# A change to a kernel

A Trainium2 kernel in raw Bass. Each change is traced through the code before it is run; then its result is given, and at the end why.

## The inputs

From the reference program:

~~~python
D_MODEL = 1024
BATCH = 1
SEQ = 2048
DEPTH = 1
DEC_BATCH = 8
DEC_SEQ = 1
PAST_LEN = 16384
PAGE_SIZE = 128
D_MIX = D_MODEL
W_A = D_MIX // 2
W_B = D_MIX - W_A
CHUNK = 128
H_A = 4
P_A = W_A // H_A
GROUP_B = 16
G_B = W_B // GROUP_B
N_STATE = 64
D_IN = 2 * W_A + W_B
N_EXPERTS = 16
N_EXPERT_GROUPS = 4
EXPERTS_PER_GROUP = N_EXPERTS // N_EXPERT_GROUPS
TOP_K = 2
D_FF_EXPERT = D_MODEL // 4
DEEPNORM_ALPHA = (2 * DEPTH) ** 0.25
DEEPNORM_BETA = (8 * DEPTH) ** -0.25
LN_EPS = 1e-5
DT_MIN = 1e-3
DT_MAX = 1e-1
kernel_name = "hymba_gmlp_s5_sharedrouter_moe_step"
~~~

The reference program's inputs, by name, type and shape:

~~~text
x_prompt: float32 [1, 2048, 1024]
x_sample: float32 [8, 1, 1024]
state_ssm_re: float32 [1, 8, 32, 64]
state_ssm_im: float32 [1, 8, 32, 64]
w_in: float32 [1, 1024, 1536]
w_out: float32 [1, 1024, 1024]
ln_v_g: float32 [1, 512]
ln_v_b: float32 [1, 512]
w_s: float32 [1, 4, 128, 128]
b_s: float32 [1, 4, 128]
ssm_a_re: float32 [1, 32, 64]
ssm_a_im: float32 [1, 32, 64]
ssm_log_dt: float32 [1, 32]
ssm_b_re: float32 [1, 32, 64, 16]
ssm_b_im: float32 [1, 32, 64, 16]
ssm_c_re: float32 [1, 32, 16, 64]
ssm_c_im: float32 [1, 32, 16, 64]
ssm_d: float32 [1, 32, 16]
w_glu: float32 [1, 32, 16, 16]
b_glu: float32 [1, 32, 16]
ln1_g: float32 [1, 1024]
ln1_b: float32 [1, 1024]
ln2_g: float32 [1, 1024]
ln2_b: float32 [1, 1024]
w_router: float32 [1024, 16]
router_bias: float32 [16]
w_gate: float32 [1, 16, 1024, 256]
w_up: float32 [1, 16, 1024, 256]
w_down: float32 [1, 16, 256, 1024]
~~~

## The kernel

This version passes the check below. Parts that the changes do not touch are left out, as marked.

~~~python
from contextlib import ExitStack, contextmanager
import concourse.bass as bass
from concourse import mybir
P = 128
F32 = mybir.dt.float32
I32 = mybir.dt.int32
F32R = mybir.dt.float32r
HIGH = -4096
PARTS = ((0, 0), (0, 1), (1, 0))
U32 = mybir.dt.uint32
ACT = mybir.ActivationFunctionType
ALU = mybir.AluOpType
AX = mybir.AxisListType.X
D = 1024
KD = D // P
SEQ = 2048
NS = 8
WA = 512
FT = WA // P
HA = 4
G, Q, N = 32, 16, 64
PAIRS = G // 2
L = 16
# ... lines 24 to 28 left out
CH = SEQ // P
E = 16
EG = 4
FF = 256
# ... lines 33 to 35 left out
ROUND = 12582912.0
PI_IN = 3.1415925
class Place:
    END = 229344
    def __init__(self, nc, at):
        self.nc, self.at = nc, at
    def __call__(self, name, shape, dt=F32):
        size = 4
        for n in shape[1:]:
            size *= n
        assert self.at + size <= self.END, f"{name} ends at {self.at + size}"
        tensor = self.nc.alloc_sbuf_tensor_at(name, shape, dt, offset=self.at)
        self.at += -(-size // 32) * 32
        return tensor
class Chain:
    def __init__(self, engine, sem):
        self.engine, self.sem, self.n, self.base = engine, sem, 0, None
    def value(self):
        return self.n if self.base is None else self.base + self.n
    def __call__(self, instruction):
        instruction.then_inc(self.sem, 1)
        self.n += 1
        self.engine.wait_ge(self.sem, self.value())
    def mark(self, instruction):
        instruction.then_inc(self.sem, 1)
        self.n += 1
    def settle(self):
        self.engine.wait_ge(self.sem, self.value())
    def enter(self, i, per):
        self.before, self.per = self.n, per
        self.base, self.n = i * per + self.before, 0
    def leave(self, times):
        assert self.n == self.per, f"{self.n} steps an iteration, not {self.per}"
        self.base, self.n = None, self.before + times * self.per
def hybrid_step(nc, a, o):
    ctx = ExitStack()
    with ctx, nc.allow_non_contiguous_dma(reason="small parameters are laid out by state"):
        KB = 1024
        keep = Place(nc, 17408)
        def sb(name, shape, dt=F32, where=keep):
            return where(name, shape, dt)
        held = []
        def phase_sem(name):
            held.append(nc.alloc_semaphore(name))
            return held[-1]
        def sems(names):
            return [phase_sem(n) for n in names.split()]
# ... lines 83 to 89 left out
        def dram(name, shape, dt=F32):
            return nc.dram_tensor(name, shape, dt).ap()
        u_dram = dram("u_blocks", [WA, L, K])
        us_dram = dram("u_sample", [NS, WA])
        sq_dram = dram("sq_mats", [PAIRS, P, 2, 4 * P])
        k_dram = dram("k_lags", [(L + HALF - 1) * Q, WA])
# ... lines 96 to 102 stand in the diff
        acc_dram = dram("acc_rows", [SEQ + NS + 2 * P, D])
        ident = sb("ident", [P, P])
        ya_at = keep.at
# ... lines 106 to 108 left out
        early_at = keep.at
# ... lines 110 to 112 left out
        cb_at = keep.at
# ... lines 114 to 124 left out
        base = keep.at
# ... lines 126 to 155 left out
        with phase() as ph:
# ... lines 157 to 205 left out
            def _(sp):
# ... lines 207 to 287 left out
            def _(gp):
                gp.memset(ident[:], 0.0).then_inc(id_zero, 1)
                gp.wait_ge(id_zero, 1)
                gp.affine_select(out=ident[:], in_=ident[:], compare_op=ALU.not_equal, fill=1.0, base=0,
                                 pattern=[[-1, P]], channel_multiplier=1).then_inc(id_ready, 1)
# ... lines 293 to 304 left out
                gp.affine_select(out=d_row[:], in_=d_row[:], compare_op=ALU.is_equal, fill=0.0, base=Q - P,
                                 pattern=[[0, G], [-1, Q]], channel_multiplier=1).then_inc(d_masked, 1)
# ... lines 307 to 311 left out
                def q_pair(pair, b):
                    sh = [P, L, Q]
# ... lines 314 to 340 left out
            def _(act):
# ... lines 342 to 413 left out
                def low(c):
                    i = c // 2
                    for h in range(2):
                        part = (slice(None), i % 2, slice(4 * h, 4 * h + 4), slice(c % 2 * P, (c % 2 + 1) * P))
                        dve.wait_ge(x_hi_set, 2 * c + h + 1)
                        v.tensor_tensor(xt[1][part], tp[h][:, :].rearrange("p (k n) -> p k n", k=4),
                                        xt[0][part].bitcast(F32), ALU.subtract).then_inc(x_lo_set, 1)
# ... lines 421 to 725 left out
        with phase() as ph:
# ... lines 727 to 748 left out
            TB = K // 8
# ... lines 750 to 833 left out
                def root(c, b):
                    gp.wait_ge(var_set, c + 1)
                    gp.tensor_tensor(rs[:, b, 1:2], rs[:, b, 0:1], half_n[:], ALU.pow).then_inc(rstd_set, 1)
# ... lines 837 to 865 left out
            def _(dve):
# ... lines 867 to 903 left out
                STEPS = 4 + K.bit_length() - 1
# ... lines 905 to 923 left out
                def gate_tile(c, b):
# ... lines 925 to 927 left out
                    for h in range(HA):
                        part = v.scalar_tensor_tensor(gt[:, b % 2, h * P:(h + 1) * P], pg[b % 2][:, h, :], g_col[:, h:h + 1],
# ... lines 930 to 1032 left out
        with phase() as ph:
# ... lines 1034 to 1051 left out
            ts = sb("ts", [P, 4, PAIRS, NS], where=ps_)
# ... lines 1053 to 1072 left out
            ptr = [ph.enter_context(nc.psum_tensor(f"p_turn{i}", [P, 4, P], F32)) for i in range(2)]
# ... lines 1074 to 1144 left out
            def _(act):
# ... lines 1146 to 1191 left out
            def _(dve):
# ... lines 1193 to 1247 left out
                def carried():
# ... lines 1249 to 1254 left out
                    sh = [P, PAIRS, NS]
# ... lines 1256 to 1288 left out
            def _(pe):
# ... lines 1290 to 1304 left out
                def outputs(pair, slot, first):
# ... lines 1306 to 1315 left out
                    for r in range(2):
                        for g in range(2):
                            rows = slice(g * N, (g + 1) * N)
# ... lines 1319 to 1349 left out
                def carried_in():
                    pe.wait_ge(h0_in, 32)
                    flat = ptr[1][:, :, :].rearrange("p a b -> p (a b)")
# ... lines 1353 to 1401 left out
        TILES = CH + 1
        BIG = 1e30
        ROWS = SEQ + NS
        NT = (2 * ROWS + E * (P - 1)) // P
        GS = 4
        NT += -NT % GS
        late = Place(nc, base + 153 * KB)
        scores = sb("scores", [P, TILES, E], where=late)
        GU = 2 * KD * FF
# ... lines 1411 to 1424 stand in the diff
            z = sb("z", [P, 2, D], where=pt)
            x1 = sb("x1", [P, 2, D], where=pt)
            ax1 = sb("ax1", [P, 2, D], where=pt)
# ... lines 1428 to 1434 left out
            ag = sb("ag1", [P, 2, 2], where=pt)
            rs = sb("rs1", [P, 2, 2], where=pt)
# ... lines 1437 to 1444 stand in the diff
            SEL = 6
            w4, w16_, rb = (sb(n, [P, k], where=tmp_s) for n, k in (("w4", EG), ("w16r", E), ("rb", E)))
            s_bi, s_m1, s_mid = (sb(n, [P, SEL, E], where=tmp_s) for n in ("s_bi", "s_m1", "s_mid"))
            s_p6 = sb("s_p6", [P, SEL, EG, 6], where=tmp_s)
# ... lines 1449 to 1457 stand in the diff
            ptr = [ph.enter_context(nc.psum_tensor(f"p_x1t{i}", [P, 4, P], F32)) for i in range(2)]
# ... lines 1459 to 1467 stand in the diff
            wd_high, wd_low = sems("d_wd_high d_wd_low")
            FIRST_D = AUNITS + BUNITS + CUNITS + GUNITS
# ... lines 1470 to 1480 left out
            def high_of(t):
                return yb_r[:, t] if t >= 0 else cb_high[:]
# ... lines 1483 to 1488 stand in the diff
                return (y[:, bass.ds(p - 1, 1)].rearrange("p o f n -> p (o f) n") for y in (ya, yb))
            block = ph.enter_context(nc.Block())
            @block.sync
            def _(sp):
# ... lines 1493 to 1495 left out
                for dst, name in ((g1_row, "ln1_g"), (b1_row, "ln1_b")):
                    sp.dma_start(dst[:], bass.AP(tensor=a[name].tensor, offset=0, ap=[[0, P], [1, D]])).then_inc(row_in, 16)
                sp.dma_start(w_r[:, :, 0:E], a["w_router"].rearrange("(k p) e -> p k e", p=P)).then_inc(wr_in, 16)
                def rows_in(p, b):
                    sp.wait_ge(x1_set, p + 1)
                    sp.dma_start(z[:, b, :], a["x_prompt"][0, bass.ds(p * P + P, P), :]).then_inc(z_in[b], 16)
# ... lines 1502 to 1512 stand in the diff
                stores(1, 1)
                for n in range(2):
                    rows = slice(SEQ + NS + n * P, SEQ + NS + n * P + P)
                    sp.dma_start(acc_dram[rows, :], ax1[:, 1, :]).then_inc(ax1_stored[1], 16)
                def units_in(p):
                    sp.wait_ge(mix_low, p * 2 + 2)
# ... lines 1519 to 1528 left out
                for p in range(2, CH + 1):
# ... lines 1530 to 1532 left out
                    if p < CH - 1:
                        rows_in(p, p % 2)
# ... lines 1535 to 1540 stand in the diff
                    sp.wait_ge(s[0], (CH // 2 + 1) * 16)
                sp.wait_ge(x1_stored[1], CH // 2 * 16)
                sp.wait_ge(ax1_stored[1], (CH // 2 + 2) * 16)
            @block.gpsimd
            def _(gp):
                def low(c, b, n=P):
                    for h, src in enumerate(mixer(c)):
                        part = slice(h * FT, (h + 1) * FT)
                        gp.wait_ge(mix_high, c * 2 + h + 1)
                        gp.tensor_tensor(mixt[1][:, b, part, 0:n], src, mixt[0][:, b, part, 0:n].bitcast(F32),
                                         ALU.subtract).then_inc(mix_low, 1)
                def root(c, b, n=P):
                    gp.wait_ge(var_set, c + 1)
                    gp.tensor_tensor(rs[0:n, b, 1:2], rs[0:n, b, 0:1], neg_half[0:n], ALU.pow).then_inc(rstd_set, 1)
# ... lines 1555 to 1563 left out
                gp.wait_ge(sc_zero, 2)
                gp.affine_select(out=live[:], in_=live[:], compare_op=ALU.is_ge, fill=0.0, base=NS - 1,
                                 pattern=[[0, 1]], channel_multiplier=-1).then_inc(sel_set, 1)
                io = dict(allow_small_or_imprecise_dtypes=True)
                gp.dma_start(rb[:], bass.AP(tensor=a["router_bias"].tensor, offset=0, ap=[[0, P], [1, E]])).then_inc(rb_in, 16)
                gp.iota(w4[:], [[-1, EG]], base=EG, channel_multiplier=0, **io).then_inc(sel_set, 1)
                gp.iota(w16_[:], [[-1, E]], base=E, channel_multiplier=0, **io).then_inc(sel_set, 1)
# ... lines 1571 to 1577 stand in the diff
                root(0, 0, NS)
# ... lines 1579 to 1610 stand in the diff
                    if not first:
                        act.wait_ge(o_prod, c - 1)
                    for h, src in enumerate(mixer(c)):
                        nc.scalar.copy(mixt[0][:, b, h * FT:(h + 1) * FT, 0:n], src).then_inc(mix_high, 1)
# ... lines 1615 to 1673 left out
            def _(dve):
                v = nc.vector
                ch = Chain(dve, ddch)
                def select(lo, n, have, sample=False, rows=P):
                    dve.wait_ge(r_set, have)
                    tt, ts, stt, rd = v.tensor_tensor, v.tensor_scalar, v.scalar_tensor_tensor, v.tensor_reduce
# ... lines 1680 to 1683 left out
                    bi, m1, mid = s_bi[0:rows, 0:n], s_m1[0:rows, 0:n], s_mid[0:rows, 0:n]
                    p6, gs, gq = s_p6[0:rows, 0:n], s_gs[0:rows, 0:n], s_gq[0:rows, 0:n]
                    red, s1, s2 = s_red[0:rows, 0:n], s_s1[0:rows, 0:n], s_s2[0:rows, 0:n]
# ... lines 1687 to 1694 left out
                    def first_max(x, weight, mid, out, k):
                        sh = [rows, n, k]
# ... lines 1697 to 1715 left out
                    if sample:
                        ch.settle()
                        for one in (oh1, oh2):
# ... lines 1719 to 1724 stand in the diff
                    for m in range(2):
                        cols = slice(m * SUP, (m + 1) * SUP)
                        v.scalar_tensor_tensor(z[0:n, b, cols], z[0:n, b, cols], ALPHA, po[b][m][0:n, :], ALU.mult,
                                               ALU.add).then_inc(z_set, 1)
                def norm(c, b, first, half, n=P):
                    dve.wait_ge(z_set, c * 2 + 2)
# ... lines 1731 to 1752 left out
                def units(p):
# ... lines 1754 to 1756 left out
                    for u, t in STEPS_D[p]:
                        v.tensor_tensor(low_of(t), raw_of(t), high_of(t).bitcast(F32), ALU.subtract).then_inc(wd_low, 1)
                dve.wait_ge(row_in, 32)
                residual(0, 0, 0, NS)
                norm(0, 0, True, 0, NS)
                residual(1, 1, 0)
# ... lines 1763 to 1777 stand in the diff
                norm(CH, 0, False, CH // 2)
                turn(CH, 0)
                select(CH + 1 - SEL, SEL, CH + 1, True)
            @block.tensor
            def _(pe):
# ... lines 1783 to 1850 left out
                pe.wait_ge(z_set, CH * 2)
# ... lines 1852 to 1855 left out
                gather_parts(CH, False)
        with phase() as ph:
# ... lines 1858 to 1878 stand in the diff
            spare, nothing = sb("spare_e", [P, 1], where=late), sb("nothing", [P, 1], where=late)
            gi, si = sb("gi", [P, GS], U32, where=late), sb("si", [P, 2], U32, where=late)
# ... lines 1881 to 1883 left out
            sl = sb("sl", [P, 2, FF], where=pt)
            hh = sb("hh", [P, 2, FF], where=pt)
# ... lines 1886 to 1894 stand in the diff
            st2, ag2 = sb("st2", [P, TILES, 2, 6], where=rows), sb("ag2", [P, TILES, 2], where=rows)
            var2, rstd2 = sb("var2", [P, TILES], where=rows), sb("rstd2", [P, TILES], where=rows)
# ... lines 1897 to 1899 left out
            rows = Place(nc, ya_at)
# ... lines 1901 to 1907 left out
            zi_at = base + 53 * KB + 2 * GU * 4
# ... lines 1909 to 1911 left out
            zi_early = sb("zi_early", [P, EARLY, D], where=Place(nc, early_at))
            rows = Place(nc, zi_at)
# ... lines 1914 to 1920 stand in the diff
            pt_xx = ph.enter_context(nc.psum_tensor("p_xt", [P, 2, 4, P], F32))
# ... lines 1922 to 1935 stand in the diff
            added = [phase_sem(f"added{i}") for i in range(2)]
            BY_ACT = 9
# ... lines 1938 to 1956 left out
            def _(sp):
# ... lines 1958 to 1966 left out
                def raw_landed(e):
                    sp.wait_ge(gu_in[e % 2], (e // 2 + 1) * 32)
                    sp.sem_inc(raw_ready, 1)
# ... lines 1970 to 1975 stand in the diff
                    down(e)
                for e in range(2):
# ... lines 1978 to 1997 left out
                sp.wait_ge(te_set, 3)
                real = [sp.value_load(tab_r[0:1, n:n + 1], min_val=16, max_val=NT * 8) for n in range(2)]
                for n in range(2):
                    sp.wait_ge(added[n], real[n])
# ... lines 2002 to 2007 stand in the diff
                for n, c in enumerate(ORDER):
                    if KINDS[n] in "PQ":
                        sp.wait_ge(lifted, 2 * lifts(n))
# ... lines 2011 to 2016 left out
                sp.wait_ge(y_stored, TILES * 16)
            @block.gpsimd
            def _(gp):
                gp.memset(nothing[:], 0.0).then_inc(nothing_set, 1)
                gp.wait_ge(nothing_set, 1)
                def gather(i, b, first):
# ... lines 2023 to 2028 stand in the diff
                    gp.indirect_dma_start(xg[:, b, :], None, x1_dram,
                                          bass.IndirectOffsetOnAxis(ap=gi[:, b:b + 1], axis=0)).then_inc(xg_in[b], 16)
                def add(i, b, first):
                    if first:
                        gp.wait_ge(lists_set, 2)
                    else:
                        gp.wait_ge(added[b], (i - b) * 8)
                    gp.tensor_copy(si[:, b:b + 1], s_idx[:, bass.ds(i, 1)]).then_inc(si_set, 1)
                    gp.wait_ge(si_set, i + 1)
                    gp.wait_ge(yo_act, i + 1)
                    gp.wait_ge(yo_dve, i + 1)
# ... lines 2040 to 2053 stand in the diff
                for b in range(GS):
                    gather(GS + b, b, False)
                    add(b, b % 2, b < 2)
# ... lines 2057 to 2091 left out
            @block.vector
            def _(dve):
                v = nc.vector
# ... lines 2095 to 2141 stand in the diff
                ch(ts(tix[:], tix_row, float(E - 1), None, ALU.min))
                ch(ts(tab[0:1, 1, :], tix[:], 1.0, None, ALU.add))
# ... lines 2144 to 2152 stand in the diff
                for n in range(2):
                    ch(ts(tab_r[:, n:n + 1], te[:, E - 1:E], 1.0 - n, None, ALU.add))
                ch(ts(tab_r[:], tab_r[:], 1, None, ALU.logical_shift_right))
                ch(ts(tab_r[:], tab_r[:], 4, None, ALU.logical_shift_left))
                v.memset(var2[:], 1.0).then_inc(te_set, 1)
                def turn(i, b):
                    for h in range(2):
                        part = slice(h * 4, h * 4 + 4)
                        dve.wait_ge(xt_hi, i * 2 + h + 1)
                        low = tt(xl[:, b, part, :], pt_x[h], xh[:, b, part, :].bitcast(F32), ALU.subtract)
                    low.then_inc(xt_lo, 1)
                def prep(i, slot, cs):
                    for c in cs:
                        at = slice(c * QG, (c + 1) * QG)
                        dve.wait_ge(hi_set, i * 4 + 4 + c + 1)
                        low = tt(wgu[:, slot, 1, at], raw[:, slot, at], wgu[:, slot, 0, at].bitcast(F32), ALU.subtract)
                        low.then_inc(prep_done if c == 3 else low_set, 1)
                def hidden(i, b, first):
# ... lines 2171 to 2177 stand in the diff
                    tt(ht[1][:, b], pt_h[:, :, :], ht[0][:, b].bitcast(F32), ALU.subtract).then_inc(ht_set, 1)
                def result(i, b, first):
# ... lines 2180 to 2182 left out
                    v.tensor_copy(yo[:, b, SUP:D], pd[1][:, :]).then_inc(yo_dve, 1)
                def step(i, b, begun=2, last=False):
# ... lines 2185 to 2243 left out
            def _(act):
# ... lines 2245 to 2273 left out
                def step(i, b, begun=2, last=False):
# ... lines 2275 to 2292 left out
                def result(i, b, first):
                    act.wait_ge(d_prod, i + 2)
                    if not first:
                        act.wait_ge(added[b], (i - b) * 8)
# ... lines 2297 to 2308 stand in the diff
                for i in range(4):
                    step(i, i % 2, i // 2)
# ... lines 2311 to 2359 left out
            @block.tensor
            def _(pe):
# ... lines 2362 to 2388 stand in the diff
                        pe.wait_ge(xt_lo, i)
                    for k in range(KD):
# ... lines 2391 to 2429 left out
                def step(i, g, start=False, last=False):
# ... lines 2431 to 2478 left out
~~~

## The check

Each version is built for the chip and then run in the instruction-level simulator with its race detector on. The run must end, and the outputs must be finite and agree with the reference within bounds. A version can fail by a data race, a semaphore race, a deadlock, NaN or inf, wrong values, a read of memory that it has not written, or a refusal by the build. The simulator fills memory that was never written with NaN and refuses most reads of bytes that still belong to an earlier tile.

## Change 1, to the kernel above

~~~diff
--- before.py
+++ after.py
@@ -96,7 +96,8 @@
         XH = 2 * P
         NH = SEQ // XH
         xt_dram = [dram(f"x_turned_{n}", [NH, P, KD * XH]) for n in ("high", "low")]
-        x1_dram = dram("x1_rows", [SEQ + NS, D])
+        XW = D + E
+        x1_dram = dram("x1_rows", [SEQ + NS, XW])
         wd_dram = [dram(f"w_down_{n}", [E, P, 4 * SUP]) for n in ("high", "low")]
         wd_src = a["w_down"][0].rearrange("e (p k) (h f) -> e p (k h) f", p=P, h=2)
         NUNITS = 4 * E
@@ -1411,14 +1412,17 @@
         QG = GU // 4
         steady = Place(nc, mixs_at)
         i48, i128 = sb("i48", [P, NT], where=steady), sb("i128", [P, P], where=steady)
-        thr, id1, valid = (sb(n, [P, TILES], where=steady) for n in ("thr", "id1", "valid"))
+        id1, xslot = sb("id1", [P, TILES], where=steady), sb("xslot", [1, NT], where=steady)
         padrow, ones_e = sb("padrow", [P, NT], where=steady), sb("ones_e", [P, E], where=steady)
         below = sb("below", [P, P], F32R, where=steady)
         late_ones = Place(nc, base - P * 4 - 32)
         ones2, less = sb("ones2", [P, P], F32R, where=late_ones), sb("less", [2, 1], where=late_ones)
         assert late_ones.at <= base
-        reset = sb("reset", [P, E, TILES], where=steady)
-        ones_f = sb("ones_f", [P, P], where=steady)
+        CHOICES = {6: (0, 4), 10: (4, 4), 13: (8, 3)}
+        LAST = sum(n for _, n in CHOICES.values())
+        comb = sb("comb", [P, TILES, E], where=steady)
+        cum = sb("cum", [P, LAST + 1, E], F32R, where=steady)
+        ones_f = sb("ones_f", [P, P], where=Place(nc, late.at))
         assert steady.at <= mixs_at + 2 * WA * 4
         with phase() as ph:
             pt = Place(nc, base)
@@ -1437,8 +1441,9 @@
             neg_half = sb("neg_half", [P, 1], where=pt)
             assert pt.at <= base + 153 * KB, pt.at - base
             kept = Place(nc, k_lag_at)
-            oh1, oh2 = (sb(n, [P, TILES, E], where=kept) for n in ("oh1", "oh2"))
-            msk = sb("msk", [P, TILES, E], F32R, where=kept)
+            oh12 = sb("oh12", [P, 2, TILES, E], where=kept)
+            oh1, oh2 = oh12[:, 0], oh12[:, 1]
+            msk = sb("msk", [P, TILES + 1, E], F32R, where=kept)
             gate_k = sb("gate_k", [P, 2, TILES], where=kept)
             assert kept.at <= k_lag_at + 2 * WA * 4
             tmp_s = Place(nc, us_at)
@@ -1449,9 +1454,11 @@
             s_gs, s_gq = sb("s_gs", [P, SEL, EG], where=tmp_s), sb("s_gq", [P, SEL, EG], where=tmp_s)
             s_red, s_s1, s_s2 = (sb(n, [P, SEL], where=tmp_s) for n in ("s_red", "s_s1", "s_s2"))
             live = sb("live", [P, 1], where=tmp_s)
+            part_k = sb("part_k", [P, 2, SEL, E], where=Place(nc, early_at))
+            assert 2 * SEL * E * 4 <= cb_at - early_at
             RG = P // 4
             w_r = sb("w_r", [P, KD, RG], where=tmp_s)
-            late_d = Place(nc, late.at)
+            late_d = Place(nc, late.at + P * 4)
             rq, fold = sb("rq", [P, P], where=late_d), sb("fold", [P, E], where=late_d)
             assert tmp_s.at <= base - P * 4 - 32
             po = [[ph.enter_context(nc.psum_tensor(f"p_out{i}{n}", [P, SUP], F32)) for n in range(2)] for i in range(2)]
@@ -1459,9 +1466,9 @@
             prt = ph.enter_context(nc.psum_tensor("p_router", [P, E], F32))
             prq = ph.enter_context(nc.psum_tensor("p_parts", [P, P], F32))
             (row_in, wr_in, half_set, mix_high, mix_low, o_prod, z_set, var_set, rstd_set, x1_set, ax1_set, x1_turned, x1t_act,
-             x1t_dve, r_prod, r_set, sc_zero, ddch, rb_in, sel_set, consts, wo_high, wo_low, rq_prod, rq_set, fold_set) = sems("""row1_in wr_in half_set mix_high mix_low o_prod z_set var1_set
+             x1t_dve, r_prod, r_set, sc_zero, ddch, rb_in, sel_set, consts, wo_high, wo_low, rq_prod, rq_set, fold_set, chosen, comb_set, dgch) = sems("""row1_in wr_in half_set mix_high mix_low o_prod z_set var1_set
              rstd1_set x1_set ax1_set x1_turned x1t_act x1t_dve r_prod r_set sc_zero ddch
-             rb_in sel_set consts wo_high wo_low rq_prod rq_set fold_set""")
+             rb_in sel_set consts wo_high wo_low rq_prod rq_set fold_set chosen comb_set dgch""")
             z_in = [phase_sem(f"z_in{i}") for i in range(2)]
             x1_stored = [phase_sem(f"x1_stored{i}") for i in range(2)]
             wd_ld, wd_st = ([phase_sem(f"d_wd_{k}{i}") for i in range(2)] for k in ("in", "stored"))
@@ -1483,6 +1490,14 @@
             def landed(p, of, each):
                 return sum(len(u) for q, u in STEPS_D.items() if q <= p and (q - p) % of == 0) * each
             ax1_stored = [phase_sem(f"ax1_stored{i}") for i in range(2)]
+            comb_stored = phase_sem("comb_stored")
+            def combine(gp, ch, lo, n):
+                at = slice(lo, lo + n)
+                for k, one in enumerate((oh1, oh2)):
+                    ch.mark(gp.tensor_tensor(part_k[:, k, 0:n], one[:, at, :], gate_k[:, k, at].unsqueeze(2).broadcast_to([P, n, E]), ALU.mult))
+                ch.settle()
+                by_rank = comb[:, at, :].rearrange("p t (j g) -> p t g j", g=EG)
+                return gp.tensor_tensor(by_rank, *(part_k[:, k, 0:n].rearrange("p t (g j) -> p t g j", g=EG) for k in range(2)), ALU.add)
             def mixer(p):
                 if isinstance(p, int) and p == 0:
                     return mixs_t[:, 0:FT, :], mixs_t[:, FT:KD, :]
@@ -1502,11 +1517,11 @@
                 def stores(p, b):
                     rows = bass.ds(p * P - P, P)
                     sp.wait_ge(x1_set, p + 1)
-                    sp.dma_start(x1_dram[rows, :], x1[:, b, :]).then_inc(x1_stored[b], 16)
+                    sp.dma_start(x1_dram[rows, 0:D], x1[:, b, :]).then_inc(x1_stored[b], 16)
                     sp.wait_ge(ax1_set, p + 1)
                     sp.dma_start(acc_dram[rows, :], ax1[:, b, :]).then_inc(ax1_stored[b], 16)
                 rows_in(0, 0)
-                sp.dma_start(x1_dram[SEQ:, :], x1[0:NS, 0, :]).then_inc(x1_stored[0], 16)
+                sp.dma_start(x1_dram[SEQ:, 0:D], x1[0:NS, 0, :]).then_inc(x1_stored[0], 16)
                 sp.wait_ge(ax1_set, 1)
                 sp.dma_start(acc_dram[SEQ:SEQ + NS, :], ax1[0:NS, 0, :]).then_inc(ax1_stored[0], 16)
                 rows_in(1, 1)
@@ -1535,6 +1550,12 @@
                     stores(p, p % 2)
                     if p - 2 in STEPS_D:
                         units_out(p - 2)
+                    if p - 2 in CHOICES:
+                        lo, n = CHOICES[p - 2]
+                        sp.wait_ge(comb_set, list(CHOICES).index(p - 2) + 1)
+                        sp.dma_start(x1_dram[lo * P:(lo + n) * P, D:].rearrange("(t p) e -> p t e", p=P),
+                                     comb[:, lo:lo + n, :]).then_inc(comb_stored, 16)
+                sp.wait_ge(comb_stored, len(CHOICES) * 16)
                 for b in range(2):
                     sp.wait_ge(wd_st[b], landed(CH + b, 2, 32))
                 for s in (x1_stored, ax1_stored):
@@ -1571,7 +1592,9 @@
                 for part in (oh1, oh2, gate_k):
                     gp.memset(part[:], 0.0).then_inc(sel_set, 1)
                 gp.wait_ge(sel_set, 6)
-                gp.tensor_copy(msk[:], oh1[:]).then_inc(sel_set, 1)
+                gp.tensor_copy(msk[:, 0:TILES], oh1[:]).then_inc(sel_set, 1)
+                gp.tensor_copy(msk[:, TILES:], oh1[:, 0:1]).then_inc(sel_set, 1)
+                gp.tensor_copy(cum[:, 0:1], oh1[:, 0:1]).then_inc(sel_set, 1)
                 gp.memset(neg_half[:], -0.5).then_inc(half_set, 1)
                 gp.wait_ge(half_set, 1)
                 low(2, 0)
@@ -1579,32 +1602,38 @@
                 low(3, 1)
                 root(1, 1)
                 gp.iota(i48[:], [[1, NT]], base=0, channel_multiplier=0, **io).then_inc(consts, 1)
-                gp.iota(i128[:], [[1, P]], base=0, channel_multiplier=0, **io).then_inc(consts, 1)
-                gp.iota(thr[:], [[P, TILES]], base=0, channel_multiplier=0, **io).then_inc(consts, 1)
+                gp.iota(i128[:], [[2, P]], base=1 - P, channel_multiplier=0, **io).then_inc(consts, 1)
                 gp.iota(id1[:], [[P, TILES]], base=1, channel_multiplier=1, **io).then_inc(consts, 1)
                 gp.iota(padrow[:], [[0, NT // 2], [P, 2]], base=ROWS + 1, channel_multiplier=1, **io).then_inc(consts, 1)
-                gp.memset(valid[:], 1.0).then_inc(consts, 1)
+                gp.iota(xslot[:], [[0, NT // GS], [XW, GS]], base=D, channel_multiplier=0, **io).then_inc(consts, 1)
                 gp.memset(ones_f[:], 1.0).then_inc(consts, 1)
                 gp.memset(ones_e[:], 1.0).then_inc(consts, 1)
-                gp.memset(reset[:], 1.0).then_inc(consts, 1)
+                gp.iota(less[:], [[0, 1]], base=0, channel_multiplier=-1, **io).then_inc(consts, 1)
+                gp.wait_ge(consts, 8)
+                gp.tensor_copy(ones2[:], ones_f[:]).then_inc(consts, 1)
                 gp.wait_ge(consts, 9)
-                gp.memset(reset[:, :, 0:1], 0.0).then_inc(consts, 1)
-                gp.affine_select(out=valid[:, CH:CH + 1], in_=valid[:, CH:CH + 1], compare_op=ALU.is_ge, fill=0.0,
-                                 base=NS - 1, pattern=[[0, 1]], channel_multiplier=-1).then_inc(consts, 1)
-                gp.tensor_copy(ones2[:], ones_f[:]).then_inc(consts, 1)
-                gp.iota(less[:], [[0, 1]], base=0, channel_multiplier=-1, **io).then_inc(consts, 1)
-                gp.wait_ge(consts, 13)
                 gp.affine_select(out=ones_f[:], in_=ones_f[:], compare_op=ALU.is_gt, fill=0.0, base=0,
                                  pattern=[[1, P]], channel_multiplier=-1).then_inc(consts, 1)
-                gp.wait_ge(consts, 14)
+                gp.wait_ge(consts, 10)
                 gp.tensor_copy(below[:], ones_f[:]).then_inc(consts, 1)
-                with gp.Fori(1, CH // 2 - 1) as i:
-                    for b in range(2):
-                        low(i * 2 + 2 + b, b)
-                        root(i * 2 + b, b)
+                ch = Chain(gp, dgch)
+                gp.wait_ge(sel_set, 9)
+                def count(step):
+                    lo, n = CHOICES[step]
+                    gp.wait_ge(chosen, list(CHOICES).index(step) + 1)
+                    combine(gp, ch, lo, n).then_inc(comb_set, 1)
+                    for t in range(lo, lo + n):
+                        ch(gp.tensor_tensor(cum[:, t + 1], cum[:, t].bitcast(F32), msk[:, t].bitcast(F32), ALU.add))
+                for p in range(2, CH - 2):
+                    low(p + 2, p % 2)
+                    root(p, p % 2)
+                    if p - 2 in CHOICES:
+                        count(p - 2)
                 low(CH, 0)
-                for p in range(CH - 2, CH + 1):
-                    root(p, p % 2)
+                root(CH - 2, 0)
+                root(CH - 1, 1)
+                count(CH - 3)
+                root(CH, 0)
             @block.scalar
             def _(act):
                 def high(c, b, first=False, n=P):
@@ -1719,6 +1748,7 @@
                             ch.mark(ts(one[:, CH, :], one[:, CH, :], live[:, 0:1], None, ALU.mult))
                         ch(ts(gate_k[:, :, CH], gate_k[:, :, CH], live[:, 0:1], None, ALU.mult))
                     ch(tt(ms, o1, o2, ALU.add))
+                    dve.sem_inc(chosen, 1)
                 def residual(c, b, half, n=P):
                     dve.wait_ge(z_in[b], (half + 1) * 16)
                     dve.wait_ge(o_prod, c + 1)
@@ -1763,15 +1793,16 @@
                 dve.wait_ge(wg_stored, GUNITS * 32)
                 turn(0, 0, True, NS)
                 norm(1, 1, True, 0)
-                CHOICES = {6: (0, 4), 10: (4, 4), 13: (8, 3)}
                 for c in range(2, CH):
                     residual(c, c % 2, c // 2)
                     turn(c - 1, 1 - c % 2, c == 2)
                     norm(c, c % 2, False, c // 2)
                     units(c - 2)
                     if c == 4:
-                        dve.wait_ge(sel_set, 7)
+                        dve.wait_ge(sel_set, 9)
                         dve.wait_ge(rb_in, 16)
+                        dve.wait_ge(consts, 11)
+                        ch(v.tensor_scalar(i128[:], i128[:], 0.5, None, ALU.mult))
                     if c in CHOICES:
                         select(*CHOICES[c], c - 1)
                 residual(CH, 0, CH // 2)
@@ -1858,21 +1889,18 @@
             pt = Place(nc, base)
             def tmp(name, shape, dt=F32):
                 return sb(name, shape, dt, where=pt)
-            m1, pos = tmp("m1", [P, TILES, E]), tmp("pos", [P, TILES, E])
-            tot_e, inc_e = (tmp(n, [P, E, TILES]) for n in ("tot_e", "inc_e"))
-            red = tmp("red", [P, 2, TILES])
-            rowf, tilef = (tmp(n, [P, 2, TILES]) for n in ("rowf", "tilef"))
-            posi, posj = tmp("posi", [P, 2, TILES], I32), tmp("posj", [P, 2, TILES], I32)
-            nt, te = tmp("nt", [P, E]), tmp("te", [P, E])
+            pos, mine = tmp("pos", [P, TILES, E]), tmp("mine", [P, 2, TILES, E])
+            red, rowf, tilef = (tmp(n, [P, 2, TILES]) for n in ("red", "rowf", "tilef"))
+            first = tmp("first", [P, E])
+            nt, te = tmp("nt", [P, E]), sb("te", [P, E], where=late)
             past, of_tile, tix, tsl = tmp("past", [P, E]), tmp("of_tile", [P, 2]), tmp("tix", [1, NT]), tmp("tsl", [1, NT])
             lst, pad = tmp("lst", [P, NT]), tmp("pad", [P, NT])
-            tilehot, hot = tmp("tilehot", [P, 2, TILES, 2, NT]), tmp("hot", [P, 2, TILES, NT])
+            hot = tmp("hot", [P, 2, TILES, NT], F32R)
             assert pt.at <= base + 35 * KB, pt.at - base
-            rowhot = sb("rowhot", [P, 2, TILES, P], where=Place(nc, base + 35 * KB))
-            gates = sb("gates", [P, NT], where=late)
+            rowhot = sb("rowhot", [P, 2, TILES, P], F32R, where=Place(nc, base + 35 * KB))
             g_idx, s_idx = sb("g_idx", [P, NT], U32, where=late), sb("s_idx", [P, NT], U32, where=late)
-            small = Place(nc, base + 51 * KB)
-            tab = sb("tab", [P, 5, NT], I32, where=small)
+            small = Place(nc, base + 51 * KB + 512)
+            tab = sb("tab", [P, 6, NT], I32, where=small)
             tab_r = sb("tab_r", [P, 2], I32, where=small)
             assert small.at <= base + 53 * KB
             tab_e = sb("tab_e", [P, E], I32, where=late)
@@ -1886,9 +1914,9 @@
             ht = [sb(f"ht_{n}", [P, 2, 2, P], F32R, where=pt) for n in ("high", "low")]
             assert pt.at <= base + 32 * KB
             pt = Place(nc, base + 35 * KB)
-            xg = sb("xg", [P, GS, D], where=pt)
-            assert pt.at <= base + 53 * KB
-            assert pt.at <= base + 51 * KB
+            xg = sb("xg", [P, GS, XW], where=pt)
+            xg_all = sb("xg_all", [P, GS * XW], where=Place(nc, base + 35 * KB))
+            assert pt.at <= base + 51 * KB + 512
             rows = Place(nc, base + 35 * KB)
             g2_row, b2_row = sb("g2_row", [P, D], where=rows), sb("b2_row", [P, D], where=rows)
             rows = Place(nc, base + 32 * KB)
@@ -1914,7 +1942,8 @@
             b_high, b_parts = (sb(n, [2, D], F32R, where=rows) for n in ("b_high", "b_parts"))
             diag = sb("diag", [P, 2, P], where=rows)
             assert rows.at <= zi_at + EARLY * D * 4
-            b_both = sb("b_both", [2, D], where=Place(nc, base + 47 * KB))
+            b_both = sb("b_both", [2, D], where=Place(nc, zi_at + 3 * D * 4))
+            assert rows.at <= zi_at + 3 * D * 4
             def row_of(c):
                 return zi_early[0:tokens(c), c, :] if c < EARLY else zi[0:tokens(c), c, :]
             pg = [ph.enter_context(nc.psum_tensor(f"p_gu{i}", [P, 2, FF], F32)) for i in range(2)]
@@ -1922,14 +1951,14 @@
             pt_x = [pt_xx[:, h] for h in range(2)]
             pt_h = ph.enter_context(nc.psum_tensor("p_ht", [P, 2, P], F32))
             pd = [ph.enter_context(nc.psum_tensor(f"p_d{i}", [P, SUP], F32)) for i in range(2)]
-            p_ls = ph.enter_context(nc.psum_tensor("p_list", [P, 2, NT], F32))
+            p_ls = ph.enter_context(nc.psum_tensor("p_list", [P, NT], F32))
             (nothing_set, cnt_prod, tables_set, hot_set, list_prod, lists_set, raw_ready, wd_ready, hi_set, prep_done,
              edch, gi_set, si_set, x_turned, xt_hi, xt_lo, gu_prod, silu_set, h_set, h_turned, ht_set, d_prod, yo_act,
              yo_dve, te_set, row2_in, half_set, var_set, rstd_set, g_set, centred, scaled, shifted, y_stored,
-             tile_set, tile_turned, diag_set, lift_prod, lifted, b_split, mean_set, ssq_set, fdch, spun, ht_high, low_set, id_set, row_set, ids_put, gates_put) = sems("""nothing_set cnt_prod tables_set2 hot_set list_prod
+             tile_set, tile_turned, diag_set, lift_prod, lifted, b_split, mean_set, ssq_set, fdch, spun, ht_high, low_set, row_set, comb_set, comb_in, egch) = sems("""nothing_set cnt_prod tables_set2 hot_set list_prod
              lists_set raw_ready wd_ready w_high_set prep_done edch gi_set si_set xg_turned xg_act xg_dve gu_prod silu_set hh_set h_turned
              ht_set d_prod yo_act yo_dve te_set row2_in half2_set var2_set rstd2_set g_set centred scaled shifted
-             y_stored tile_set tile_turned diag_set lift_prod lifted b_split mean_set ssq_set fdch spun ht_high w_low_set id_set row_set ids_put gates_put""")
+             y_stored tile_set tile_turned diag_set lift_prod lifted b_split mean_set ssq_set fdch spun ht_high w_low_set row_set comb_set2 comb_in egch""")
             acc_in = [phase_sem(f"acc_in{c}") for c in range(TILES)]
             gu_in = [phase_sem(f"gu_in{i}") for i in range(2)]
             wd_in = [phase_sem(f"wd_in{i}") for i in range(2)]
@@ -1970,6 +1999,9 @@
                 def down_landed(e):
                     sp.wait_ge(wd_in[e % 2], (e // 2 + 1) * 32)
                     sp.sem_inc(wd_ready, 1)
+                sp.wait_ge(comb_set, 1)
+                sp.dma_start(x1_dram[LAST * P:SEQ, D:].rearrange("(t p) e -> p t e", p=P), comb[:, LAST:CH, :]).then_inc(comb_in, 16)
+                sp.dma_start(x1_dram[SEQ:, D:], comb[0:NS, CH, :]).then_inc(comb_in, 16)
                 for e in range(2):
                     gate_up(e)
                 for e in range(2):
@@ -2002,6 +2034,7 @@
                 rows_in([c for c in ORDER if c < EARLY or c == CH])
                 sp.wait_ge(prep_done, NT)
                 sp.wait_ge(x_turned, NT)
+                sp.wait_ge(h_set, NT - 2)
                 for dst, name in ((g2_row, "ln2_g"), (b_both, "ln2_b"), (b2_row, "ln2_b")):
                     sp.dma_start(dst[:], bass.AP(tensor=a[name].tensor, offset=0, ap=[[0, dst.shape[0]], [1, D]])).then_inc(row2_in, 16)
                 rows_in([c for c in ORDER if EARLY <= c < CH])
@@ -2023,6 +2056,7 @@
                     if not first:
                         gp.wait_ge(xg_in[b], (i - b) * (16 // GS))
                         gp.wait_ge(x_turned, i - GS + 1)
+                        gp.wait_ge(h_set, i - GS + 1)
                     gp.tensor_copy(gi[:, b:b + 1], g_idx[:, bass.ds(i, 1)]).then_inc(gi_set, 1)
                     gp.wait_ge(gi_set, i + 1)
                     gp.tensor_tensor(spare[:], nothing[:], nothing[:], ALU.add)
@@ -2040,14 +2074,8 @@
                     gp.tensor_tensor(spare[:], nothing[:], nothing[:], ALU.add)
                     gp.indirect_dma_start(acc_dram, bass.IndirectOffsetOnAxis(ap=si[:, b:b + 1], axis=0),
                                           yo[:, b, :], None, compute_op=ALU.add).then_inc(added[b], 16)
-                st_ = [P, TILES, NT]
-                gp.wait_ge(id_set, 1)
-                for k in range(2):
-                    gp.wait_ge(hot_set, k + 1)
-                    gp.tensor_tensor(tilehot[:, k, :, 0, :], hot[:, k], id1[:].unsqueeze(2).broadcast_to(st_), ALU.mult).then_inc(ids_put, 1)
-                rest = [P, TILES - BY_ACT, NT]
-                gp.tensor_tensor(tilehot[:, 1, BY_ACT:, 1, :], hot[:, 1, BY_ACT:], gate_k[:, 1, BY_ACT:].unsqueeze(2).broadcast_to(rest),
-                                 ALU.mult).then_inc(ids_put, 1)
+                combine(gp, Chain(gp, egch), LAST, SEL).then_inc(comb_set, 1)
+                gp.wait_ge(comb_in, 32)
                 gp.wait_ge(lists_set, 1)
                 for b in range(GS):
                     gather(b, b, True)
@@ -2095,47 +2123,37 @@
                 ch = Chain(dve, edch)
                 tt, ts, stt, rd = v.tensor_tensor, v.tensor_scalar, v.scalar_tensor_tensor, v.tensor_reduce
                 dve.wait_ge(cnt_prod, 1)
-                cnt, pre = (pd[n][:, 0:TILES * E].rearrange("p (t g j) -> p t g j", g=EG, j=E // EG) for n in (1, 0))
-                by_rank = "p (j g) t -> p t g j"
-                ch(v.tensor_copy(tot_e[:].rearrange(by_rank, g=EG), cnt))
-                flat = "p e t -> p (e t)"
-                ch(v.tensor_tensor_scan(inc_e[:].rearrange(flat), reset[:].rearrange(flat), tot_e[:].rearrange(flat), 0.0,
-                                        ALU.mult, ALU.add))
-                by_e = [P, E, TILES]
-                ch(tt(reset[:], inc_e[:, :, TILES - 1:TILES].broadcast_to(by_e), thr[:].unsqueeze(1).broadcast_to(by_e), ALU.is_gt))
-                ch(rd(nt[:], reset[:], axis=AX, op=ALU.add))
-                ch(ts(nt[:], nt[:], 1.0, None, ALU.max))
+                pre = pd[0][:, 0:TILES * E].rearrange("p (t e) -> p t e", e=E)
+                cnt = pd[0][:, TILES * E:(TILES + 1) * E].rearrange("p (g j) -> p j g", g=EG)
+                by_rank = "p (j g) -> p j g"
+                HALF_TILE = (P - 1) / 2
+                ch(ts(nt[:].rearrange(by_rank, g=EG), cnt, HALF_TILE, 1.0 / P, ALU.add, ALU.mult))
+                ch(ts(nt[:], nt[:], ROUND, None, ALU.add))
+                ch(ts(nt[:], nt[:], -ROUND, 1.0, ALU.add, ALU.max))
                 ch(v.tensor_tensor_scan(te[:], ones_e[:], nt[:], 0.0, ALU.mult, ALU.add))
-                ts(tab_e[:], te[:], 1.0, None, ALU.add).then_inc(te_set, 1)
-                ch(tt(nt[:], te[:], nt[:], ALU.subtract))
-                ch(tt(inc_e[:], inc_e[:], tot_e[:], ALU.subtract))
-                ch(stt(inc_e[:], nt[:].unsqueeze(2).broadcast_to(by_e), float(P), inc_e[:], ALU.mult, ALU.add))
-                ch(tt(pos[:].rearrange("p t (g j) -> p t g j", g=EG), pre, inc_e[:].rearrange(by_rank, g=EG), ALU.add))
-                for k, oh in enumerate((oh1, oh2)):
-                    ch(tt(m1[:], oh[:], pos[:], ALU.mult))
-                    ch(rd(red[:, k, :], m1[:], axis=AX, op=ALU.add))
-                ch(v.tensor_copy(posi[:], red[:]))
-                ch(ts(posj[:], posi[:], P - 1, None, ALU.bitwise_and))
-                ch(v.tensor_copy(rowf[:], posj[:]))
-                ch(ts(posj[:], posi[:], 7, None, ALU.logical_shift_right))
-                ch(v.tensor_copy(tilef[:], posj[:]))
-                tt(id1[:], id1[:], valid[:], ALU.mult).then_inc(id_set, 1)
-                sh, st_ = [P, TILES, P], [P, TILES, NT]
-                dve.wait_ge(id_set, 1)
+                ch(stt(first[:].rearrange("p (g j) -> p j g", g=EG), te[:].rearrange(by_rank, g=EG), -HALF_TILE / P,
+                       nt[:].rearrange(by_rank, g=EG), ALU.add, ALU.subtract))
+                ch(stt(pos[:], first[:].unsqueeze(1).broadcast_to([P, TILES, E]), float(P), pre, ALU.mult, ALU.add))
+                ch(tt(mine[:], oh12[:], pos[:].unsqueeze(1).broadcast_to([P, 2, TILES, E]), ALU.mult))
+                ch(rd(red[:], mine[:], axis=AX, op=ALU.add))
+                ch(ts(tilef[:], red[:], 1.0 / P, ROUND, ALU.mult, ALU.add))
+                ch(ts(tilef[:], tilef[:], -ROUND, None, ALU.add))
+                ch.mark(stt(rowf[:], tilef[:], -float(P), red[:], ALU.mult, ALU.add))
+                st_ = [P, TILES, NT]
                 for k in range(2):
                     tt(hot[:, k], i48[:].unsqueeze(1).broadcast_to(st_), tilef[:, k, :].unsqueeze(2).broadcast_to(st_),
                        ALU.is_equal).then_inc(hot_set, 1)
-                for k in range(2):
-                    tt(rowhot[:, k], i128[:].unsqueeze(1).broadcast_to(sh), rowf[:, k, :].unsqueeze(2).broadcast_to(sh),
-                       ALU.is_equal).then_inc(row_set, 1)
+                    ch.settle()
+                    for c in range(TILES):
+                        ts(rowhot[:, k, c], i128[:], rowf[:, k, c:c + 1], id1[:, c:c + 1], ALU.is_equal, ALU.mult).then_inc(row_set, 1)
                 ch(ts(past[:], te[:], id1[:, 0:1], None, ALU.is_lt))
                 rd(of_tile[:, 0:1], past[:], axis=AX, op=ALU.add).then_inc(tile_set, 1)
                 ch(tt(past[:], past[:], te[:], ALU.mult))
                 rd(of_tile[:, 1:2], past[:], axis=AX, op=ALU.max).then_inc(tile_set, 1)
+                ts(tab_e[:], te[:], 1.0, None, ALU.add).then_inc(te_set, 1)
                 dve.wait_ge(list_prod, 1)
-                ch(ts(lst[:], p_ls[:, 0, :], -1.0, None, ALU.add))
-                ch(ts(pad[:], lst[:], 0.0, None, ALU.max))
-                v.tensor_copy(g_idx[:], pad[:]).then_inc(lists_set, 1)
+                ts(g_idx[:], p_ls[:, :], -1.0, 0.0, ALU.add, ALU.max).then_inc(lists_set, 1)
+                ch(ts(lst[:], p_ls[:, :], -1.0, None, ALU.add))
                 dve.wait_ge(tile_turned, 1)
                 tix_row, tfl_row = (pg[1][0:1, k, 0:NT] for k in range(2))
                 ch(ts(tab[0:1, 3, :], tfl_row, 1.0, None, ALU.add))
@@ -2144,9 +2162,8 @@
                 ch(ts(tab[0:1, 0, :], tab[0:1, 1, :], 1, None, ALU.bitwise_and))
                 ch(v.tensor_copy(tsl[:], tab[0:1, 0, :]))
                 ch(ts(tab[0:1, 2, :], tsl[:], -1.0, 1.0, ALU.mult, ALU.add))
+                ch(tt(tab[0:1, 5, :], tix[:], xslot[:], ALU.add))
                 ts(tab[0:1, 4, :], tix[:], 2.0, float(E), ALU.add, ALU.min).then_inc(te_set, 1)
-                ch(v.tensor_copy(gates[:], p_ls[:, 1, :]))
-                dve.wait_ge(lists_set, 1)
                 ch(stt(pad[:], lst[:], 0.0, padrow[:], ALU.is_lt, ALU.mult))
                 ch(tt(pad[:], lst[:], pad[:], ALU.add))
                 v.tensor_copy(s_idx[:], pad[:]).then_inc(lists_set, 1)
@@ -2171,7 +2188,8 @@
                     dve.wait_ge(silu_set, i + 1)
                     if not first:
                         dve.wait_ge(h_turned, i - 1)
-                    v.scalar_tensor_tensor(hh[:, b, :], pg[b][:, 1, :], gates[:, bass.ds(i, 1)], sl[:, b, :], ALU.mult,
+                    at = dve.value_load(tab[0:1, 5, bass.ds(i, 1)], min_val=D, max_val=GS * XW - 1)
+                    v.scalar_tensor_tensor(hh[:, b, :], pg[b][:, 1, :], xg_all[:, bass.ds(at, 1)], sl[:, b, :], ALU.mult,
                                            ALU.mult).then_inc(h_set, 1)
                 def tail(i, b, first):
                     dve.wait_ge(ht_high, i + 1)
@@ -2297,12 +2315,6 @@
                     nc.scalar.copy(yo[:, b, 0:SUP], pd[0][:, :]).then_inc(yo_act, 1)
                 act.wait_ge(raw_ready, 1)
                 high(1)
-                act.wait_ge(hot_set, 1)
-                for c in range(TILES):
-                    nc.scalar.mul(tilehot[:, 0, c, 1, :], hot[:, 0, c, :], gate_k[:, 0, c:c + 1]).then_inc(gates_put, 1)
-                act.wait_ge(hot_set, 2)
-                for c in range(BY_ACT):
-                    nc.scalar.mul(tilehot[:, 1, c, 1, :], hot[:, 1, c, :], gate_k[:, 1, c:c + 1]).then_inc(gates_put, 1)
                 act.wait_ge(te_set, 2)
                 act.wait_ge(lists_set, 2)
                 turn_b(0, 0)
@@ -2362,27 +2374,31 @@
                 t = nc.tensor
                 pe.sem_inc(d_prod, 1)
                 flat = msk[:].rearrange("p t e -> p (t e)")
-                t.matmul(pd[0][:, 0:TILES * E], below[:], flat, start=True, stop=True)
-                t.matmul(pd[1][:, 0:TILES * E], ones2[:], flat, start=True, stop=True).then_inc(cnt_prod, 1)
+                t.matmul(pd[0][:, 0:(TILES + 1) * E], below[:], flat, start=True, stop=False)
+                t.matmul(pd[0][:, 0:LAST * E], ones2[:], cum[:, 0:LAST].rearrange("p t e -> p (t e)"), start=False, stop=False)
+                rest = pd[0][:, 0:(TILES + 1) * E].rearrange("p (t e) -> p t e", e=E)
+                n = TILES + 1 - LAST
+                t.matmul(rest[:, LAST:], ones2[:], cum[:, LAST:LAST + 1].broadcast_to([P, n, E]), start=False, stop=False)
+                for c in range(LAST, TILES):
+                    n = TILES - c
+                    mm = t.matmul(rest[:, c + 1:], ones2[:], msk[:, c:c + 1].broadcast_to([P, n, E]), start=False, stop=(c == TILES - 1))
+                mm.then_inc(cnt_prod, 1)
                 def idle_products(n):
                     for _ in range(n):
                         mm = t.matmul(pt_h[:, 0, :], ident[:], ident[:], start=True, stop=True)
                     mm.then_inc(spun, 1)
-                idle_products(48)
+                idle_products(18)
                 for k in range(2):
-                    pe.wait_ge(row_set, k + 1)
-                    pe.wait_ge(ids_put, (1, 3)[k])
-                    pe.wait_ge(gates_put, (TILES, TILES + BY_ACT)[k])
+                    pe.wait_ge(hot_set, k + 1)
                     for c in range(TILES):
-                        mm = t.matmul(p_ls[:, :, :].rearrange("p a b -> p (a b)"), rowhot[:, k, c, :],
-                                      tilehot[:, k, c].rearrange("p a b -> p (a b)"), start=(k == 0 and c == 0),
-                                      stop=(k == 1 and c == TILES - 1))
+                        pe.wait_ge(row_set, k * TILES + c + 1)
+                        mm = t.matmul(p_ls[:, :], rowhot[:, k, c], hot[:, k, c], start=(k + c == 0), stop=(k == 1 and c == TILES - 1))
                 mm.then_inc(list_prod, 1)
                 pe.wait_ge(tile_set, 2)
                 for k in range(2):
                     mm = t.transpose(pg[1][0:1, k, 0:P], of_tile[:, k:k + 1], ident[:])
                 mm.then_inc(tile_turned, 1)
-                idle_products(32)
+                idle_products(10)
                 def turn(i, b, first):
                     pe.wait_ge(xg_in[b], (i - b) * (16 // GS) + 16)
                     if not first:
~~~

### Trace

1. Hunks in order.
- `x1_dram` widens to `XW = 1040`.
- Constants: `thr`, `valid`, `reset` go; `xslot`, `comb`, `cum` come; `ones_f` moves to `late.at`.
- `oh12` holds `oh1`, `oh2`; `msk` gains a tile.
- `part_k` at `early_at`; `late_d` moves up 512 bytes.
- Semaphores `chosen`, `comb_set`, `dgch`, `comb_stored`; new `combine`.
- `stores` write columns `0:D`; SP stores `comb` into `D:`.
- GpSimd: zero copies into `msk` and `cum`, new constants, loop unrolled with `count`.
- `select` ends with `dve.sem_inc(chosen, 1)`; VectorE halves `i128`.
- Last phase: `pos`, `mine`, `hot`, `rowhot` (F32R), `tab` with 6 rows, `xg` wider with alias `xg_all`, `b_both` moved, `p_ls` narrower.
- New waits on `h_set`, `comb_set`, `comb_in`; new count arithmetic; the gate is read at `value_load`; ScalarE gate products go; PE accumulates in `pd[0]`.

2. Constants of the change: `TILES = 17`, `LAST = 4 + 4 + 3 = 11`, `NT = (4112 + 2032) // 128 = 48`. The final `select(11, 6, ...)` covers tiles 11 to 16, which matches `combine(..., LAST, SEL)`.

3. Space.
- `steady`: `i48` 192 + `i128` 512 + `id1` 96 + `xslot` 192 + `padrow` 192 + `ones_e` 64 + `below` 512 + `comb` 1088 + `cum` 768 = 3616, within 4096.
- `kept`: 2176 + 1152 + 160 = 3488, within 4096.
- `xg`: 4 × 1040 × 4 = 16640. 35 KB + 16640 = 52480 against 51 KB + 512 = 52736, so the assert holds.
- `small`: 52736 + 1152 + 32 = 53920 against 54272.
- `rowhot`: 17408 bytes from 35840 ends at 53248, so it covers the first 512 bytes of `tab`. `tab` is first written after `dve.wait_ge(list_prod, 1)`, when PE has finished reading `rowhot`.
- `pd[0]` takes 18 × 16 = 288 columns; `SUP` is 512 by `yo[:, b, SUP:D]` and two halves.
- The assert on `cb_at - early_at` depends on lines left out.

4. `sel_set` and `consts`. `live`, two iotas and three memsets give 6; three copies give 9, matching both `wait_ge(sel_set, 9)`. The copies read `oh1` after `gp.wait_ge(sel_set, 6)`. `consts`: eight writers, then `ones2` 9, `affine_select` 10, `below` 11. `dve.wait_ge(consts, 11)` orders the halving of `i128` after its iota, giving j − 63.5.

5. `chosen`. Do the GpSimd reads of `msk` see finished data? `ch(tt(ms, o1, o2, ALU.add))` increments `ddch` on completion and waits for it; `dve.sem_inc(chosen, 1)` comes after that wait. The Trainium skill, PSUM page, warns that a sequencer increment alone is no completion signal; here the chain's wait supplies it. The count is cumulative, so earlier marked steps are covered as well. Where `gate_k` is written in `select` is left out.

6. Deadlock in this phase? `count(6)` runs at p = 8, after `root(8)`, and needs the `select` at c = 6, which VectorE passed before setting `var_set` for tile 8. `count(13)` follows `root(15)`; the select at c = 13 is earlier still. SP waits for `comb_set` 1 at p = 8, 2 at p = 12, 3 at p = 15. Between `root(8)` and `count(6)` GpSimd waits only on `chosen`, so SP is released. `comb_stored` ends at 48.

7. `part_k` reuse. `combine` marks two products, settles, then adds into `comb` with `then_inc(comb_set, 1)`. The next `combine` overwrites `part_k[:, k, 0:n]`. Does GpSimd wait for that add? It never waits on `comb_set`. It does wait, through `ch`, on the later `cum` adds, which follow the add in its queue. The Trainium skill, GPSIMD Engine Reference, says each Q7 core works its own 16 partitions and takes instructions in order, and completion needs all eight cores. A finished `cum` add therefore implies the finished `comb` add. Whether the detector draws that inference the Trainium skill does not say; a small risk remains. The `cum` chain waits at every step.

8. Are `early_at` and `late.at` free in this phase? `ones_f` now lies on the start of the `late` allocations of the last phase (`te`, `g_idx`), and is last read by the `below` copy, one phase earlier. `rq` starts 512 bytes on. Other users of `early_at` here are left out; `zi_early` is filled only after the `added` waits, long after the last `combine`.

9. Counts. `below` gives rows earlier in the same tile; `ones2 @ cum[t]` adds tiles before t for t ≤ 10; `cum[11]` goes to tiles 11 to 17; c = 11 to 16 add `msk[c]` to later tiles. Column block 17 is the total, `msk[17]` being zero. The first matmul has `start=True` over all 288 columns, so all bits are set for the rest. `nt`: count 1 gives 64.5/128, rounds to 1; 128 gives 1.496, to 1; 129 gives 1.504, to 2; 0 is raised to 1. `red` = first tile × 128 − 63.5 + position; divided by 128 it lies within ±0.496 of the tile. `rowf` = row − 63.5, matching `i128`.

10. Order among the new VectorE steps. `rowf` is marked and `ch.settle()` precedes the `rowhot` products; `tilef` is chained. `tab_e` now follows, reading `te`, chained earlier, and still gives the first of three `te_set` increments. `hot_set` k + 1 and `row_set` up to 34 match PE's waits. Both pointer scalars are fp32. The removed `dve.wait_ge(lists_set, 1)` guarded `pad` against the `g_idx` copy, which no longer reads `pad`. `g_idx` and `lst` only read `p_ls` on one engine.

11. Gate columns of `x1_dram`. Tiles 0 to 10 land before the phase ends; tile t maps to rows t × 128, as before through `id1`. Tiles 11 to 15 and the 8 sample rows follow `sp.wait_ge(comb_set, 1)`, and the gathers follow `gp.wait_ge(comb_in, 32)`. All 2056 rows are written; pad rows gather row 0. `comb` is stored by rank, j × 4 + g, the order of `te` and so of `tix`. `at` = 1024 + 1040 × (i mod 4) + `tix`, at most 4159 = `GS * XW - 1`.

12. `xg_all` against the gathers. Gather i overwrites slot b after `h_set` ≥ i − 3, so `hidden(i - 4)` is done. The read sits at a register offset: `hidden(i)` reads slot i mod 4, ordered after gather i through `xg_in`, PE and `silu_set`. Gathers into other slots may be in flight, on other bytes. The bytes were written under the name `xg` and are read under `xg_all`. The simulator refuses most reads of bytes belonging to an earlier tile, and nothing in the printed code writes `xg_all`: its bytes always belong to `xg`. A deliberate write and read through two names has no visible precedent in the printed lines; moving `b_both` off `xg` suggests the owner is tracked.

13. The new `h_set` wait in `gather(GS + b)` precedes `add(b)`; `hidden(b)` does not need `add(b)`. SP's `NT - 2` covers slots 0 and 1, where `g2_row` and `b2_row` (8192 bytes) lie: tiles 44 and 45.

14. Weighing. Values, counts and waits close. The read through `xg_all` of bytes written only as `xg` occurs on every schedule, at `hidden(0)`, and should be refused as another tile's data. Step 7's race is only possible. A pass follows if overlapping names are accepted.

Verdict before the run: it reads memory that it has not written, or goes out of bounds (chance of passing: 42 in 100).

### Result

The version read memory that it had not written, or went out of bounds.

~~~text
RuntimeError: Attempt to read data for sbuf tensor xg_all_8453 (id: 205) accessed memory that's potentially conflicting with
  - xg_8452 (line 47, 
~~~

## Trying a fix

Steps 12 and 14 found this fault: the refused tensor `xg_all_8453` is the alias read in `hidden`, and `xg_8452` owns the gathered bytes; the message is cut after "line 47,". The repair needs one allocation, with `xg` as its view. Separately, step 13 passed over `b_both`: its new place likely overlaps gate/up weights, so as a precaution SP waits for all `NT`.

~~~diff
--- before.py
+++ after.py
@@ -1915,6 +1915,6 @@
             assert pt.at <= base + 32 * KB
             pt = Place(nc, base + 35 * KB)
-            xg = sb("xg", [P, GS, XW], where=pt)
-            xg_all = sb("xg_all", [P, GS * XW], where=Place(nc, base + 35 * KB))
+            xg_all = sb("xg_all", [P, GS * XW], where=pt)
+            xg = xg_all[:, :].rearrange("p (g d) -> p g d", g=GS)
             assert pt.at <= base + 51 * KB + 512
             rows = Place(nc, base + 35 * KB)
@@ -2035,5 +2035,5 @@
                 sp.wait_ge(prep_done, NT)
                 sp.wait_ge(x_turned, NT)
-                sp.wait_ge(h_set, NT - 2)
+                sp.wait_ge(h_set, NT)
                 for dst, name in ((g2_row, "ln2_g"), (b_both, "ln2_b"), (b2_row, "ln2_b")):
                     sp.dma_start(dst[:], bass.AP(tensor=a[name].tensor, offset=0, ap=[[0, dst.shape[0]], [1, D]])).then_inc(row2_in, 16)
~~~

Gathers now write `xg_all` through the view `xg`, so the gate read finds its own tensor's bytes; the register-offset slice stays on the tensor, as built before. The space is still 16640 bytes. `h_set` reaches `NT` after the last `hidden`, which should need nothing that SP issues later. The risk lies in left-out uses of `xg` as a tensor, and in a fault of the tail that the early stop hid. A pass is likelier than not. Chance of passing: 77 in 100.

The patched version passed the check.

The pass confirms that one allocation ends the refusal. That hunk keeps address, offset and size, so only the check's objection goes. The wait for `NT` rests on a guess at left-out lines about where the weights lie. The hazard is not proven. It may add more order than needed: the final loads now wait for the last two `hidden` calls as well.

## Why change 1 failed

The deciding rule is the checker's, shown by the message: most reads through one tensor of bytes that belong to another are refused, this one among them, even where the address is right and the waits order the accesses. Before the change the gate came from the separate tile `gates`, so nothing read the gathered rows under a second name.

By the code only the checker objects to the alias: start address and element offset are the same in both versions. Neither version was run on a chip.

The trace in hindsight. Step 12 decided it: "written under the name `xg` and are read under `xg_all`", and step 14 ranked it first. Step 5 overlooks one printed write of `gate_k` in `select`, the scaling of column `CH` by `live`; its other writes there are left out.

Step 12's remark that moving `b_both` "suggests the owner is tracked" was a guess; its ordering through PE and `silu_set` rested partly on left-out lines, as did steps 5 and 8. Step 13 works out the `NT - 2` wait for `g2_row` and `b2_row` but does not ask what still uses the new place of `b_both`, which the same wait releases; the printed lines do not settle that. The trip, `hidden(0)`, is likely but not named in the message.

The second suspect, `part_k` reuse in step 7, stands unchanged in the patched version and was not flagged, nor was the register-offset read beside gathers in flight; that settles the simulator only.

To carry over. When a change adds a second allocation at an existing tensor's address to get another shape, check which name writes the bytes and which reads them. The simulator refused this read under a name that no printed line writes, and accepted a `rearrange` view of a single allocation.
